# A change to a kernel

A Trainium2 kernel in raw Bass. Each change is traced through the code before it is run; then its result is given, and at the end why.

## The inputs

From the reference program:

~~~python
D_MODEL = 1024
BATCH = 1
SEQ = 128
DEPTH = 2
DEC_BATCH = 1
DEC_SEQ = 256
PAST_LEN = 128
F32 = jnp.float32
GRID_W = 64
ROPE_THETA = 10000.0
NORM_EPS = 1e-6
NEG_BIG = -1e30
LOG_TINY = 1e-30
Q_BLOCK = 128
N_EVEN = (DEPTH + 1) // 2
N_ODD = DEPTH // 2
SWA_HEADS = 8
SWA_KV_HEADS = 2
SWA_GROUP = SWA_HEADS // SWA_KV_HEADS
SWA_HEAD_DIM = 64
SWA_WIDTH = SWA_HEADS * SWA_HEAD_DIM
SWA_WINDOW = 128
SWA_BLOCK = 128
HGRN_HEADS = 4
HGRN_KEY_DIM = 128
HGRN_VAL_DIM = 128
HGRN_WIDTH = HGRN_HEADS * HGRN_KEY_DIM
HGRN_CHUNK = 64
EVEN_SIZES = (SWA_WIDTH, SWA_KV_HEADS * SWA_HEAD_DIM, SWA_KV_HEADS * SWA_HEAD_DIM,
              HGRN_WIDTH, HGRN_WIDTH, HGRN_WIDTH, HGRN_WIDTH, HGRN_WIDTH)
EVEN_SPLIT_POINTS = tuple(sum(EVEN_SIZES[:i + 1]) for i in range(len(EVEN_SIZES) - 1))
EVEN_IN_WIDTH = sum(EVEN_SIZES)
EVEN_MIX_WIDTH = SWA_WIDTH + HGRN_WIDTH
MLA_HEADS = 16
MLA_Q_RANK = 384
MLA_KV_RANK = 256
MLA_NOPE_DIM = 64
MLA_ROPE_DIM = 32
MLA_V_DIM = 64
~~~

The reference program's inputs, by name, type and shape:

~~~text
x_prompt: float32 [1, 128, 1024]
x_sample: float32 [1, 256, 1024]
c: float32 [1, 1024]
cache_swa_k: float32 [1, 1, 128, 2, 64]
cache_swa_v: float32 [1, 1, 128, 2, 64]
state_hgrn: float32 [1, 1, 2, 4, 128, 128]
cache_mla_ckv: float32 [1, 1, 128, 256]
cache_mla_krope: float32 [1, 1, 128, 32]
c_ctx: float32 [1024]
mod_w: float32 [2, 1024, 6144]
mod_b: float32 [2, 6144]
norm1_w: float32 [2, 1024]
norm2_w: float32 [2, 1024]
final_norm_w: float32 [1024]
even_w_in: float32 [1, 1024, 3328]
even_w_out: float32 [1, 1024, 1024]
swa_sink: float32 [1, 8]
hgrn_lb_fwd: float32 [1, 512]
hgrn_lb_bwd: float32 [1, 512]
hgrn_gnorm_w: float32 [1, 128]
mla_w_dq: float32 [1, 1024, 384]
mla_qnorm_w: float32 [1, 384]
mla_w_uq: float32 [1, 384, 1536]
mla_w_dkv: float32 [1, 1024, 288]
mla_kvnorm_w: float32 [1, 256]
mla_w_ukv: float32 [1, 256, 2048]
mla_w_o: float32 [1, 1024, 1024]
moe_router_group_w: float32 [2, 1024, 4]
moe_router_group_b: float32 [2, 4]
moe_router_expert_w: float32 [2, 4, 1024, 8]
moe_router_expert_b: float32 [2, 4, 8]
moe_w_gate: float32 [2, 32, 1024, 256]
moe_w_up: float32 [2, 32, 1024, 256]
moe_w_down: float32 [2, 32, 256, 1024]
~~~

## The kernel

This version passes the check below. Parts that the changes do not touch are left out, as marked.

~~~python
import concourse.bass as bass
from concourse import mybir
from contextlib import ExitStack
P = 128
D = 1024
DC = D // P
NT = 3
TOK = NT * P
HEADS, KVH, HD = 8, 2, 64
GH = 4
QKV = (HEADS + 2 * KVH) * HD
MH, QR, KVR, RD, ND, VD = 16, 384, 256, 32, 64, 64
EXPERTS, GROUPS, PER = 32, 4, 8
FF = 256
BANKS = 8
# ... lines 16 to 22 left out
SLOT = 4096
LEVELS = [64, 32, 16, 8, 4, 2, 1]
# ... lines 25 to 31 left out
def attention_groups(layer):
    return [(g, t) for g in range(2 if layer == 0 else 4) for t in range(NT)]
def key_tiles(t):
# ... lines 35 to 49 stand in the diff
MOD_AFTER = ({0: ((), (11,)), 1: ((), (12,)), 2: ((), (13,)), 3: ((), (14,)), 4: ((), (15,)), 5: ((14, 15), ())},
             {0: ((), (16,)), 2: ((), (17,)), 4: ((), (18,)), 5: ((), (19,)), 6: ((), (20,)), 7: ((), (21,)),
              8: ((), (22,)), 9: ((), (23,))})
LEVELS_AFTER_GROUP = {2: (0, 1), 4: (2,), 5: (3,), 6: (4,), 8: (5,), 9: (6,), 10: (DIAG,)}
def mod_behind(n):
    return MOD_FIRST + n
# ... lines 56 to 59 left out
def matmul_jobs():
    jobs = []
    def add(key, eng):
        jobs.append((key, eng))
    def values(first, end):
        for kt in range(first, end):
# ... lines 66 to 106 left out
    def to_features(kind, layer, t):
        for k in range(2):
            add((kind, layer, t, k), "v" if k else "a")
    def modulation(n):
        if turned_before(n) is not None:
            add(("modT", turned_before(n)), "v")
        add(("mod", n), "v")
    def late(turned, made):
        for n in turned:
            add(("modT", n), "v")
# ... lines 117 to 122 left out
        for k in range(2):
            add(("h2B", layer, t, k), "a")
# ... lines 125 to 130 stand in the diff
        modulation(n)
    add(("modT", MOD_FIRST - 1), "v")
    for layer in range(2):
        if layer == 0:
            for n, b in enumerate(WIN_ORDER):
                kind, block = ("qff", b - 2) if 2 <= b < 5 else ("qkv", b) if b < 2 else ("vg", b - 5)
                for i in range(GH if kind == "qff" else NT):
                    add((kind, block, i), "a")
                    levels = LEVELS_AFTER_GROUP.get(NT * (n - 3) + i, ()) if n >= 3 else ()
                    if 0 in levels:
                        for t in range(NT):
                            add(("far", t), "a")
# ... lines 143 to 150 left out
        else:
            for t in range(NT):
                to_features("hT", layer, t)
# ... lines 154 to 168 left out
        to_features("h2T", layer, 0)
        project(layer, 2)
        add(("router", layer, 0), "v")
        to_features("h2T", layer, 1)
# ... lines 173 to 175 left out
        to_features("h2T", layer, 2)
# ... lines 177 to 181 left out
def build(nc, I, O, mod_dram, h2_dram, *y_dram):
# ... lines 183 to 186 left out
    number = {key: n for n, (key, _) in enumerate(jobs)}
# ... lines 188 to 192 left out
    with ExitStack() as ctx:
        def sb(name, shape, dt=f32):
            return ctx.enter_context(nc.sbuf_tensor(name, shape, dt))
        def sem(name):
            return ctx.enter_context(nc.semaphore(name))
        X = sb("X", [P, NT, D])
        hT = sb("hT", [P, DC, TOK])
        GATE = sb("GATE", [P, 2, 2, D])
        MODC = sb("MODC", [P, 2, 4, DC, 2])
        NW = sb("NW", [P, 4, DC])
# ... lines 203 to 212 left out
        banks = [ctx.enter_context(nc.psum_tensor(f"bank{i}", [P, 512], f32)) for i in range(BANKS)]
# ... lines 214 to 337 left out
        ktab = sb("ktab", [P, P + PAIRS + 2 * EXPERTS + 2 * NT])
        ident_in = sem("ident_in")
        normw_in = sem("norm_weights_in")
# ... lines 341 to 347 stand in the diff
        weight_in = [sem(f"weight_in{i}") for i in range(RING)]
        modbias_in = [sem(f"modbias_in{i}") for i in range(2)]
        slot_used = [sem(f"slot_used{i}") for i in range(RING)]
        bank_filled = sem("bank_filled")
# ... lines 352 to 402 left out
        def add_block(key, src, shape, slot):
            turn_of.append(slot_of.count(slot))
            slot_of.append(slot)
            blocks.append((key, src, shape))
# ... lines 407 to 423 stand in the diff
            if n + 2 < nwin:
                big_block(n + 2)
        for m in range(mod_behind(nwin), 16):
            mod_block(m, (1, 0, 2, 1, 0)[m - mod_behind(nwin)])
        for n in range(2):
            add_block(("wout", 0, n), rows(I["even_w_out"][0], DC)[:, :, n * 512:n * 512 + 512], (DC, 512), 2 - n)
        add_block(("dkv",), rows(I["mla_w_dkv"][0], DC), (DC, KVR + RD), 0)
        add_block(("dq",), rows(I["mla_w_dq"][0], DC), (DC, QR), 1)
        add_block(("ukv",), rows(I["mla_w_ukv"][0], 2), (2, 2048), 2)
        for n in range(2):
            add_block(("uq", n), rows(I["mla_w_uq"][0], 3)[:, :, n * 768:n * 768 + 768], (3, 768), n)
        for m in range(16, MODS):
            if m == 22:
                add_block(("wout", 1, 0), rows(I["mla_w_o"][0], DC)[:, :, 0:512], (DC, 512), 2)
            mod_block(m, (0, 0, 1, 0, 1, 0, 1, 0)[m - 16])
        add_block(("wout", 1, 1), rows(I["mla_w_o"][0], DC)[:, :, 512:1024], (DC, 512), 1)
        blockno = {key: n for n, (key, _, _) in enumerate(blocks)}
        first1 = blockno[("dkv",)]
        def block_view(key):
            n = blockno[key]
            c, w = blocks[n][2]
            return RINGB[:, slot_of[n], 0:c * w].rearrange("p (c n) -> p c n", c=c)
        def weights_arrived(eng, key):
            n = blockno[key]
            eng.wait_ge(weight_in[slot_of[n]], 16 * (turn_of[n] + 1))
        def filled(eng, key):
            n = number[key]
            eng.wait_ge(bank_filled, n + 1)
            return banks[n % BANKS]
        def emptied_now(eng, key):
            n = number[key]
            eng.wait_ge(emptied[jobs[n][1]], drains[n])
# ... lines 456 to 470 left out
        def token_banks(layer, t):
            first = number[("hT", 1, t, 0)] if layer == 0 else 2 * t
            return [(first + n) % BANKS for n in range(2)]
# ... lines 474 to 479 left out
        def _(sp):
            over = [None]
            def load(n):
                if turn_of[n]:
                    sp.wait_ge(slot_used[slot_of[n]], turn_of[n])
                key, src, (c, w) = blocks[n]
                sp.dma_start(block_view(key), src).then_inc(weight_in[slot_of[n]], 16)
                if key[0] == "mod":
                    load_bias(key[1])
            def load_bias(m):
                if m == 0:
                    sp.wait_ge(bias_cleared, 1)
                if m >= 2:
# ... lines 493 to 499 stand in the diff
                B = PAIRS * layer
                def load_pair(i):
                    q = i % SETS
                    gu, dn = pair_gu(q), pair_dn(q)
                    half = SLOT // 4
                    halves = ((0, half), (half, 2 * half)) if i == SETS else ((0, 2 * half),)
# ... lines 506 to 566 left out
        def _(pool):
# ... lines 568 to 574 left out
            def spread_gate(layer, part):
                for par in range(2):
                    pool.wait_ge(modrow_out[par], 32 * (2 * layer + part + 1))
                for g in range(2):
                    src = mod_dram[layer, g:g + 1, (part * 3 + 2) * D:(part * 3 + 3) * D]
                    dma(GATE[:, part, g, :], src.to_broadcast([P, D]), mod_gate_in)
            def clear_results(layer):
                pool.wait_ge(zero_made, layer + 1)
                dma(y_dram[layer].rearrange("j t d -> (j t) d").rearrange("(p r) (h d) -> p (r h) d", p=P, h=2),
                    ZERO[layer].unsqueeze(1).to_broadcast([P, 4 * NT, 512]), y_cleared)
            def router(layer):
                if layer:
                    emptied_now(pool, ("router", 0, 2))
# ... lines 588 to 591 left out
                dma(BR[:, 0:4], I["moe_router_group_b"][layer:layer + 1, :].to_broadcast([P, 4]), router_in)
                dma(BR[:, 4:36], I["moe_router_expert_b"][layer].rearrange("g e -> (g e)").unsqueeze(0).to_broadcast([P, 32]), router_in)
            def pairs(layer):
# ... lines 595 to 609 left out
                gather(1)
                for i in range(PAIRS):
                    if i + 2 < PAIRS:
# ... lines 613 to 619 stand in the diff
            dma(MASK, I["k_mask"], tables_in)
            dma(rope_cs[:], I["k_rope64"], tables_in)
            dma(rope32[:], I["k_rope32"], tables_in)
            dma(sink[:], I["swa_sink"][0:1, :].to_broadcast([P, HEADS]), tables_in)
            dma(gnw[:], I["hgrn_gnorm_w"][0:1, :].to_broadcast([P, P]), tables_in)
# ... lines 625 to 634 left out
            emptied_now(pool, ("qkv", 1, 0))
# ... lines 636 to 649 left out
            dma(qnw[:, 0:QR], I["mla_qnorm_w"][0:1, :].to_broadcast([P, QR]), l1params_in)
            dma(qnw[:, QR:QR + KVR], I["mla_kvnorm_w"][0:1, :].to_broadcast([P, KVR]), l1params_in)
# ... lines 652 to 668 left out
            dma(normw, I["final_norm_w"].unsqueeze(0).to_broadcast([P, D]), final_in)
            pool.wait_ge(stored, 16 * 6)
        @block.tensor
        def _(pe):
# ... lines 673 to 677 left out
            def bank(key):
                n = number[key]
                if n >= BANKS:
                    pe.wait_ge(emptied[jobs[n - BANKS][1]], drains[n - BANKS])
                return banks[n % BANKS]
# ... lines 683 to 688 stand in the diff
                    b = bank((kind, layer, t, k))
                    for j in range(4):
# ... lines 691 to 693 left out
            def readout_transposed(t):
                b = bank(("mixT", t))
# ... lines 696 to 698 left out
            def turned(m):
                pe.wait_ge(modrow_ready, m + 1)
                nc.tensor.transpose(bank(("modT", m))[:, 0:P], row_of(m), ident[:]).then_inc(bank_filled, 1)
            def late(turns, made):
                for m in turns:
                    turned(m)
                for m in made:
                    modulation(m)
            def modulation(m):
                if turned_before(m) is not None:
                    turned(turned_before(m))
                key = ("mod", m)
                weights_arrived(pe, key)
                w = block_view(key)
                out = bank(key)
# ... lines 714 to 718 left out
                used(key, key)
            def used(key, block):
                pe.wait_ge(bank_filled, number[key] + 1)
                pe.sem_inc(slot_used[slot_of[blockno[block]]], 1)
            def values(first, end):
                kv = block_view(("ukv",)).rearrange("p c (h n) -> p c h n", h=MH)
                for kt in range(first, end):
                    for k in range(2):
                        out = bank(("val", kt, k))
                        contract(out[:, :], lambda c: CKVT[:, c, kt * P:(kt + 1) * P],
                                 lambda c: kv[:, c, 8 * k:8 * k + 8, ND:], 2).then_inc(bank_filled, 1)
            def far_levels():
                for lv in range(2):
                    new_input()
                for t in range(NT):
                    out = bank(("far", t))
# ... lines 735 to 786 left out
            def attention(layer):
                groups = attention_groups(layer)
                def queries_keys(g):
# ... lines 790 to 792 left out
                    for i in range(2):
                        key = ("kT", g, i)
# ... lines 795 to 817 left out
                def scores(n):
# ... lines 819 to 827 left out
                    if layer == 0:
                        for i, hs in enumerate(score_heads(layer, t)):
                            out = bank(("score", layer, n, i))
                            for j, h in enumerate(hs):
                                half = slice(64 * (h % 2), 64 * (h % 2) + 64)
# ... lines 833 to 836 left out
                    else:
                        for h in range(4):
                            half = slice(64 * (h % 2), 64 * (h % 2) + 64)
# ... lines 840 to 845 left out
                    if masked:
                        far = 3 if t == 1 else 2
# ... lines 848 to 967 left out
            def pairs(layer):
# ... lines 969 to 1006 left out
                def down(i):
# ... lines 1008 to 1011 left out
                    for n in range(2):
                        for c in range(2):
                            for e in range(2):
                                last = nc.tensor.matmul(banks[5 + n][64 * e:64 * e + 64, :], ACTT[:, c, 64 * e:64 * e + 64],
# ... lines 1016 to 1024 left out
            def place(layer):
                B = PAIRS * layer
                pe.wait_ge(hot_ready, layer + 1)
                for t in range(NT):
                    for k in range(LAST):
                        for n, b in enumerate(token_banks(layer, t)):
                            pe.wait_ge(y_copied, B + PAIRS if k or b in (5, 6) else B + PAIRS - 1)
                            y = (YS, YLAST)[k][:, n * 512:(n + 1) * 512]
                            last = nc.tensor.matmul(banks[b][:, :], HOT[:, k, t * P:(t + 1) * P], y,
                                                    start=(k == 0), stop=(k == LAST - 1))
                    last.then_inc(placed, 1)
            def every_expert(layer):
                F = fb[layer]
                with pe.If(over[0]):
                    pe.wait_ge(pairs_over, layer + 1)
                    with pe.Fori(0, EXPERTS // 2) as i:
                        for q in range(2):
                            pe.wait_ge(F[f"gu_in{q}"], 32 + 32 * i)
                            for f in range(2):
                                pe.wait_ge(F["act_ready"], 2 * q + f + 1 + 4 * i)
                                for g in range(2):
                                    last = contract(banks[2 * g + f][:, 0:TOK], lambda c: every_gu[:, g, c, f::2],
                                                    lambda c: hT[:, c, :], DC)
# ... lines 1048 to 1050 left out
                            for j in range(6):
                                n, t = divmod(j, NT)
                                k = 6 * q + j
                                pe.wait_ge(F["y_emptied"], k + 1 + 12 * i)
                                contract(banks[4 + k % 4][:, :], lambda c: AT[:, q, c, t * P:(t + 1) * P],
                                         lambda c: every_dn[:, c, n * 512:(n + 1) * 512], 2).then_inc(F["y_done"], 1)
# ... lines 1057 to 1069 stand in the diff
            for layer in range(2):
                if layer == 0:
                    new_input()
                else:
                    for t in range(NT):
                        new_input()
                        transposed("hT", 1, t)
                    for t in range(NT):
                        for k in range(2):
                            emptied_now(pe, ("hT", 1, t, k))
                if layer == 0:
                    for nth, b in enumerate(WIN_ORDER):
                        weights_arrived(pe, ("win", b))
                        w = block_view(("win", b))
                        if b in (0, 1, 5, 6):
                            for t in range(NT):
                                key = ("qkv", b, t) if b < 2 else ("vg", b - 5, t)
                                out = bank(key)
                                contract(out[:, 0:blocks[blockno[("win", b)]][2][1]],
                                         lambda c: hT[:, c, t * P:(t + 1) * P], lambda c: w[:, c, :], DC)\
                                    .then_inc(bank_filled, 1)
                                if t == NT - 1:
                                    used(key, ("win", b))
                                levels = LEVELS_AFTER_GROUP.get(NT * (nth - 3) + t, ())
                                if 0 in levels:
                                    far_levels()
                                elif levels:
                                    near_level(levels[0])
# ... lines 1098 to 1103 stand in the diff
                            used(key, ("win", b))
                        modulation(mod_behind(nth))
                    pe.wait_ge(tables_in, 16 * 8)
                    new_input()
                    for t in range(NT):
                        out = bank(("qT", t))
# ... lines 1110 to 1112 left out
                    for k in range(2):
                        out = bank(("kT0", k))
# ... lines 1115 to 1117 left out
                    emptied_now(pe, ("qT", 2))
                    emptied_now(pe, ("kT0", 1))
                    attention(0)
                else:
                    for b, nm, n in ((1, "dkv", KVR + RD), (0, "dq", QR)):
                        weights_arrived(pe, (nm,))
                        w = block_view((nm,))
                        for t in range(NT):
                            out = bank(("dqkv", b, t))
                            contract(out[:, 0:n], lambda c: hT[:, c, t * P:(t + 1) * P], lambda c: w[:, c, :], DC)\
# ... lines 1128 to 1130 left out
                    for k in range(2):
                        out = bank(("ckvT", k))
# ... lines 1133 to 1137 left out
                    out = bank(("krT",))
# ... lines 1139 to 1141 left out
                    emptied_now(pe, ("krT",))
                    weights_arrived(pe, ("ukv",))
                    values(0, 2)
                    new_input()
                    for t in range(NT):
                        out = bank(("cqT", t))
# ... lines 1148 to 1150 left out
                    emptied_now(pe, ("cqT", NT - 1))
# ... lines 1152 to 1159 left out
        def _(act):
# ... lines 1161 to 1172 left out
            def emptied_by_me(ins):
                ins.then_inc(emptied["a"], 1)
            nc.scalar.preload_act_table_set("natural_log_exp_and_others")
            def norm(t, now=False):
                if not now:
                    go()
# ... lines 1179 to 1191 stand in the diff
                                               scale=MODC[:, layer, 2 * which + 1, c, g:g + 1],
                                               bias=MODC[:, layer, 2 * which, c, g:g + 1])
                emptied_by_me(ins)
            def back(layer, t):
                for k in range(2):
                    b = filled(act, ("h2B", layer, t, k))
                    emptied_by_me(nc.scalar.activation(MIX[:, t, k * 512:(k + 1) * 512], b[:, :], ACT.Copy))
                emptied_now(act, ("h2B", layer, t, 1))
                act.dma_start(h2_dram[t * P:(t + 1) * P, :], MIX[:, t, :]).then_inc(h2_out, 16)
            def values(first, end):
                for kt in range(first, end):
                    for k in range(2):
                        bk = filled(act, ("val", kt, k))
                        emptied_by_me(nc.scalar.activation(VAL[:, kt, k * 512:(k + 1) * 512], bk[:, :], ACT.Copy))
            def attention(layer, after=None):
                groups = attention_groups(layer)
                scale = 0.125 if layer == 0 else 96 ** -0.5
                def exps(n):
# ... lines 1210 to 1216 left out
                    if n >= 2:
                        gp, tp = groups[n - 2]
                        act.wait_ge(bank_filled, number[("pT", layer, n - 2, len(key_tiles(tp)) - 1)] + 1)
# ... lines 1220 to 1223 left out
                    for h in range(4):
# ... lines 1225 to 1228 left out
                        b = banks[number[("score", layer, n, i)] % BANKS]
                        src = b[:, j * nk:(j + 1) * nk]
                        ins = nc.scalar.activation(pr[:, h, :], src, ACT.Exp, bias=nb[:, h:h + 1], scale=scale,
                                                   accum_out=rs[:, h:h + 1])
                        if h == share[i][-1]:
                            emptied_by_me(ins)
                def results(n):
                    g, t = groups[n]
                    b = filled(act, ("pv", layer, n))
                    emptied_by_me(nc.scalar.activation(hT[:, 2 * g:2 * g + 2, t * P:(t + 1) * P],
                                                       b[:, 0:2 * P].rearrange("p (j n) -> p j n", j=2), ACT.Copy))
                def queries_keys(g):
                    if g >= 2:
                        act.wait_ge(bank_filled, number[("score", 1, 3 * (g - 2) + 2, 3)] + 1)
# ... lines 1243 to 1260 left out
                for n, (g, t) in enumerate(groups):
# ... lines 1262 to 1268 left out
                    for i in range(min(TURNED_BY_SCALAR[layer], len(key_tiles(t)))):
                        b = filled(act, ("pT", layer, n, i))
                        if n >= len(pt):
                            act.wait_ge(bank_filled, number[("pv", layer, n - len(pt))] + 1)
# ... lines 1273 to 1276 left out
            def pairs(layer):
                B = PAIRS * layer
                def gate_silu(i):
                    act.wait_ge(gu_filled, B + i + 1)
                    at_least(act, act_made, B + i)
                    nc.scalar.activation(GE, banks[2 + i % 2][:, 0:FF], ACT.Silu).then_inc(gate_ready, 1)
                def copy_x(i):
                    act.wait_ge(xt_filled, B + i + 1)
                    nc.scalar.activation(XGT[:, 0:4, :], banks[0][:, :].rearrange("p (c n) -> p c n", c=4), ACT.Copy)\
                        .then_inc(xt_ready["a"], 1)
                def copy_act(i):
                    act.wait_ge(actt_filled, B + i + 1)
                    at_least(act, y_filled, B + i)
                    nc.scalar.activation(ACTT, banks[4][:, 0:2 * P].rearrange("p (f n) -> p f n", f=2), ACT.Copy)\
# ... lines 1291 to 1297 left out
            def every_expert(layer):
                F = fb[layer]
                with act.If(over[0]):
                    act.wait_ge(pairs_over, layer + 1)
                    with act.Fori(0, EXPERTS // 2) as i:
                        for q in range(2):
                            for f in range(2):
                                act.wait_ge(F["gu_done"], 2 * q + f + 1 + 4 * i)
                                act.wait_ge(F["act_ready"], 2 * q + f + 1 + 4 * i)
                                nc.scalar.activation(EE[:, f, :], banks[f][:, 0:TOK], ACT.Silu)\
# ... lines 1308 to 1317 left out
            act.wait_ge(tokens_in, 32)
            act.wait_ge(cond_ready, 1)
# ... lines 1320 to 1326 stand in the diff
            nc.scalar.activation(lbs[:, 3, :, :], lbs[:, 2, :, :], ACT.Ln, scale=float(2.0 ** 60))
            done(nc.scalar.activation(lbs[:, 4, :, :], lbs[:, 1, :, :], ACT.Ln, scale=-1.0, bias=1.0))
            for layer in range(2):
                if layer:
                    norm(0)
                    norm(1)
                    modulated("hT", 1, 0)
                    norm(2)
                    modulated("hT", 1, 1)
                    modulated("hT", 1, 2)
                if layer == 0:
                    def one_less(t):
                        link(nc.scalar.activation(t, t, ACT.Exp, scale=-1.0))
                        done(nc.scalar.activation(t, t, ACT.Ln, bias=1.0))
                    for d in range(2):
                        for h in range(GH):
                            bk = filled(act, ("qff", d + 1, h))
                            emptied_by_me(nc.scalar.activation(FORGET[d][:, h * TOK:(h + 1) * TOK], bk[:, 0:TOK], ACT.Copy))
                        emptied_now(act, ("qff", d + 1, GH - 1))
# ... lines 1346 to 1348 left out
                        for h in range(GH):
                            hs = slice(h * TOK, (h + 1) * TOK)
                            ins = nc.scalar.activation(TD[d][:, hs], FORGET[d][:, hs], ACT.Abs, bias=lbs[:, 5, d, h:h + 1])
                        link(ins)
                        one_less(TD[d])
                    for h in range(GH):
                        bk = filled(act, ("qff", 0, h))
                        emptied_by_me(nc.scalar.activation(QH[:, h, :], bk[:, 0:TOK], ACT.Silu))
# ... lines 1357 to 1361 left out
                    for n, b in enumerate((0, 1, 5, 6)):
                        for t in range(NT):
                            key = ("qkv", b, t) if b < 2 else ("vg", b - 5, t)
                            bk = filled(act, key)
                            if b < 2:
                                w = 512 if b == 0 else 256
                                emptied_by_me(nc.scalar.activation(QKVt[:, t, 512 * b:512 * b + w], bk[:, 0:w], ACT.Copy))
                            else:
                                emptied_by_me(nc.scalar.activation((VV, GG)[b - 5][:, t, :], bk[:, :],
                                                                   ACT.Silu if b == 6 else ACT.Copy))
# ... lines 1372 to 1389 left out
                    def recurrence(n):
                        if n < 4:
                            bk = filled(act, ("kdT", n))
                            if n:
                                act.wait_ge(bank_filled, number[("state", n - 1)] + 1)
# ... lines 1395 to 1439 left out
        def _(dve):
# ... lines 1441 to 1457 left out
            def emptied_by_me(ins):
                ins.then_inc(emptied["v"], 1)
# ... lines 1460 to 1462 left out
            def to_features(kind, layer, t):
                b = filled(dve, (kind, layer, t, 1))
                emptied_by_me(v.tensor_copy(hT[:, 4:8, t * P:(t + 1) * P], b[:, :].rearrange("p (c n) -> p c n", c=4)))
            def modulated(kind, layer, t):
                which, g = (1 if kind == "h2T" else 0), (0 if t == 0 else 1)
                b = filled(dve, (kind, layer, t, 1))
                for c in range(4, 8):
                    ins = v.tensor_scalar(hT[:, c, t * P:(t + 1) * P], b[:, (c - 4) * P:(c - 3) * P],
                                          MODC[:, layer, 2 * which + 1, c, g:g + 1], MODC[:, layer, 2 * which, c, g:g + 1],
                                          ALU.mult, ALU.add)
                emptied_by_me(ins)
            def attention(layer, after=None):
# ... lines 1475 to 1511 left out
                for n, (g, t) in enumerate(groups):
# ... lines 1513 to 1524 left out
                    for i in range(TURNED_BY_SCALAR[layer], len(key_tiles(t))):
                        b = filled(dve, ("pT", layer, n, i))
                        if n >= len(pt):
                            dve.wait_ge(bank_filled, number[("pv", layer, n - len(pt))] + 1)
# ... lines 1529 to 1532 left out
            def queries_keys(g):
# ... lines 1534 to 1538 left out
                if g >= 2:
                    dve.wait_ge(bank_filled, number[("score", 1, 3 * (g - 2) + 2, 3)] + 1)
# ... lines 1541 to 1558 left out
            def residual(layer, t):
# ... lines 1560 to 1562 left out
                for n in range(2):
                    cs = slice(n * 512, (n + 1) * 512)
# ... lines 1565 to 1671 left out
            def pairs(layer):
                B = PAIRS * layer
                def activate(i):
                    dve.wait_ge(gate_ready, B + i + 1)
                    at_least(dve, actt_filled, B + i)
                    v.tensor_tensor(ACTV, banks[2 + i % 2][:, FF:2 * FF], GE, ALU.mult).then_inc(act_made, 1)
# ... lines 1678 to 1681 left out
                def copy_y(i):
# ... lines 1683 to 1686 left out
                    for n in range(2):
                        cs = slice(n * 512, (n + 1) * 512)
                        ins = v.scalar_tensor_tensor(out=y[:, cs], in0=banks[5 + n][:, :], scalar=SHARE[:, i:i + 1], in1=GS[:, cs],
                                                     op0=ALU.mult, op1=ALU.mult)
                    ins.then_inc(y_copied, 1)
                def copy_x(i):
                    dve.wait_ge(xt_filled, B + i + 1)
                    v.tensor_copy(XGT[:, 4:8, :], banks[1][:, :].rearrange("p (c n) -> p c n", c=4)).then_inc(xt_ready["v"], 1)
# ... lines 1695 to 1720 left out
            def add_placed(layer, t):
                dve.wait_ge(placed, NT * layer + t + 1)
                for n, b in enumerate(token_banks(layer, t)):
                    cs = slice(n * 512, (n + 1) * 512)
                    ins = v.tensor_tensor(X[:, t, cs], X[:, t, cs], banks[b][:, :], ALU.add)
                link(ins)
                dve.sem_inc(to_act, 1)
            def every_expert(layer):
# ... lines 1729 to 1734 left out
                with dve.If(over[0]):
# ... lines 1736 to 1739 left out
                    with dve.Fori(0, EXPERTS // 2) as i:
                        for q in range(2):
                            for f in range(2):
                                n = 2 * q + f
                                dve.wait_ge(F["gate_done"], n + 1 + 4 * i)
                                v.tensor_tensor(AT[:, q, f, :], banks[2 + f][:, 0:TOK], EE[:, f, :], ALU.mult)\
                                    .then_inc(F["act_ready"], 1)
                            for j in range(6):
# ... lines 1748 to 1752 left out
                                v.scalar_tensor_tensor(out=ys, in0=banks[4 + k % 4][:, :], scalar=OVER[:, t, bass.ds(2 * i + q, 1)],
# ... lines 1754 to 1757 left out
                        chain(v.tensor_tensor(X[:, t, :], X[:, t, :], YACC[:, t, :], ALU.add))
                dve.sem_inc(experts_over, 1)
# ... lines 1760 to 1773 stand in the diff
                for m in made:
                    modulation(m)
            def modulation(m):
                if turned_before(m) is not None:
                    turned(turned_before(m))
                bk = filled(dve, ("mod", m))
                dve.wait_ge(modbias_in[m % 2], 32 * (m // 2 + 1))
                if m >= 2:
                    if is_gate(m - 2):
                        dve.wait_ge(modrow_out[m % 2], 32 * (2 * ((m - 2) // 12) + (1 if (m - 2) % 12 > 6 else 0) + 1))
                    else:
                        dve.wait_ge(bank_filled, number[("modT", m - 2)] + 1)
                v.tensor_tensor(row_of(m), bk[:, 0:P], bias_of(m), ALU.add).then_inc(modrow_ready, 1)
                dve.wait_ge(modrow_ready, m + 1)
# ... lines 1788 to 1793 stand in the diff
                v.memset(iota[:, 8 + j:9 + j], float(64 + j))
            get()
            link(v.tensor_scalar(cond1[:], cond1[:], 1.0, None, ALU.add))
            link(v.reciprocal(cond1[:], cond1[:]))
            v.tensor_tensor(cond[:, :, 0:2], cond1[:].rearrange("p g c -> p c g"), cond2[:].rearrange("p g c -> p c g"), ALU.mult)\
                .then_inc(cond_ready, 1)
            for m in range(MOD_EARLY):
# ... lines 1801 to 1806 stand in the diff
                to_features("hT", 0, t)
# ... lines 1808 to 1816 stand in the diff
            feed(ins)
            v.memset(ZERO[0], 0.0).then_inc(zero_made, 1)
            dve.wait_ge(lb_in, 32)
# ... lines 1820 to 1829 left out
            for layer in range(2):
                if layer:
# ... lines 1832 to 1836 left out
                    modulated("hT", 1, 0)
# ... lines 1838 to 1840 left out
                    modulated("hT", 1, 1)
                    normalised(2)
                    modulated("hT", 1, 2)
                if layer == 0:
# ... lines 1845 to 1847 left out
                    for d in range(2):
# ... lines 1849 to 1853 left out
                        for h in range(GH):
                            hs = slice(h * TOK, (h + 1) * TOK)
# ... lines 1856 to 1865 left out
                        for h in range(GH):
                            hs = slice(h * TOK, (h + 1) * TOK)
                            ins = v.scalar_tensor_tensor(out=GK[:, d, hs], in0=GK[:, d, hs], scalar=lbs[:, 4, d, h:h + 1],
# ... lines 1869 to 1871 left out
                    def exponents(lv):
# ... lines 1873 to 1876 left out
                        half = LEVELS[lv]
# ... lines 1878 to 1957 left out
                    for u, (d, t) in enumerate(UNITS):
# ... lines 1959 to 1961 left out
                        ins = v.tensor_tensor(KDEC[u].rearrange("p (h n) -> p h n", h=GH), end.to_broadcast([P, GH, P]), gk, ALU.subtract)
# ... lines 1963 to 1976 left out
                    for d in range(2):
                        qi = QI[d].rearrange("p t (h n) -> p t h n", h=GH)
                        ins = v.tensor_tensor(qi, qi, QH.rearrange("p h (t n) -> p t h n", t=NT)[:, 1:NT], ALU.mult)
# ... lines 1980 to 1987 left out
                    def recurrence(n):
                        if 1 <= n <= 4:
# ... lines 1990 to 1998 left out
                            for h in range(GH):
                                hs = slice(h * P, (h + 1) * P)
                                ins = v.scalar_tensor_tensor(out=ST[:, 2 + u, hs], in0=ST[:, u - 2, hs], scalar=decay[:, u - 2, h:h + 1],
# ... lines 2002 to 2013 left out
                else:
# ... lines 2015 to 2022 left out
                    def compressed(b, lo, n):
                        get()
                        for t in range(NT):
                            r = small[:, 48 + 3 * b + t:49 + 3 * b + t]
                            ins = v.scalar_tensor_tensor(out=CQ[:, t, lo:lo + n], in0=CQ[:, t, lo:lo + n], scalar=r,
# ... lines 2028 to 2075 left out
                dve.wait_ge(modc_ready, 2 * layer + 2)
# ... lines 2077 to 2149 left out
    arrays, I, O = {}, {}, []
    for name, a in given.items():
        arrays[f"in_{name}"] = a
        I[name] = nc.dram_tensor(f"in_{name}", a.shape, mybir.dt.from_np(a.dtype), kind="ExternalInput").ap()
# ... lines 2154 to 2160 left out
~~~

## The check

Each version is built for the chip and then run in the instruction-level simulator with its race detector on. The run must end, and the outputs must be finite and agree with the reference within bounds. A version can fail by a data race, a semaphore race, a deadlock, NaN or inf, wrong values, a read of memory that it has not written, or a refusal by the build. The simulator fills memory that was never written with NaN and refuses most reads of bytes that still belong to an earlier tile.

## Change 1, to the kernel above

~~~diff
--- before.py
+++ after.py
@@ -35,15 +35,22 @@
     return [0] if t == 0 else [1, 2, 3]
 MODS = 24
 MOD_FIRST = 4
-MOD_EARLY = 3
+MOD_EARLY = 2
 def is_gate(n):
     return n % 12 // 2 in (2, 5)
 def column_of(n):
-    m = n % 12 // 2
-    return m if m < 2 else m - 1
+    if n % 12 < MOD_FIRST:
+        return n % 2
+    return n % 12 // 2 - 1
+def half_of(n):
+    return n % 12 // 2 if n % 12 < MOD_FIRST else n % 2
+def columns_of(n):
+    b = (0, 2, 1, 3)[n % 12] if n % 12 < MOD_FIRST else n % 12
+    return slice(512 * b, 512 * b + 512)
 def turned_before(n):
-    m = n - (1 if n < MOD_FIRST else 2)
-    return m if m >= (0 if n < MOD_FIRST else MOD_FIRST) and n not in (16, 17) and not is_gate(m) else None
+    if n < MOD_FIRST:
+        return n - 1 if n % 2 else None
+    return n - 2 if n - 2 >= MOD_FIRST and n not in (16, 17) and not is_gate(n - 2) else None
 WIN_ORDER = (3, 4, 2, 0, 1, 5, 6)
 TURNED_BY_SCALAR = (1, 2)
 MOD_LATE = 12
@@ -125,6 +132,7 @@
     for n in range(MOD_EARLY):
         modulation(n)
     add(("norms",), "v")
+    add(("modT", MOD_EARLY - 1), "v")
     for t in range(NT):
         to_features("hT", 0, t)
     for n in range(MOD_EARLY, MOD_FIRST):
@@ -341,7 +349,9 @@
         lb_in = sem("lower_bounds_in")
         final_in = sem("final_norm_in")
         bias_cleared = sem("bias_cleared")
+        bank_cleared = sem("bank_cleared")
         modc_ready = sem("modulation_columns_ready")
+        modc_half = sem("modulation_columns_half_ready")
         tables_in = sem("tables_in")
         cond_in = sem("cond_in")
         tokens_in = sem("tokens_in")
@@ -407,17 +417,18 @@
         def rows(ap, chunks):
             return ap.rearrange("(c p) n -> p c n", c=chunks)
         def mod_block(n, slot=2):
-            b = n % 12
-            add_block(("mod", n), I["mod_w"][n // 12].rearrange("(p c) n -> p c n", c=DC)[:, :, b * 512:b * 512 + 512], (DC, 512), slot)
+            add_block(("mod", n), I["mod_w"][n // 12].rearrange("(p c) n -> p c n", c=DC)[:, :, columns_of(n)], (DC, 512), slot)
         WIN = [(0, 512), (512, 768), (768, 1280), (1280, 1792), (1792, 2304), (2304, 2816), (2816, 3328)]
-        for n in range(MOD_FIRST):
-            mod_block(n, (2, 0, 1, 2)[n])
         win = rows(I["even_w_in"][0], DC)
         nwin = len(WIN_ORDER)
         def big_block(n):
             lo, hi = WIN[WIN_ORDER[n]]
             add_block(("win", WIN_ORDER[n]), win[:, :, lo:hi], (DC, hi - lo), n % 2)
+        mod_block(0, 2)
+        mod_block(1, 1)
         big_block(0)
+        mod_block(2, 2)
+        mod_block(3, 1)
         big_block(1)
         for n in range(nwin):
             mod_block(mod_behind(n))
@@ -493,7 +504,7 @@
                     sp.wait_ge(modrow_ready, m - 1)
                 if m == MOD_LATE:
                     sp.wait_ge(out_ready, 1)
-                bias = I["mod_b"][m // 12, m % 12 * 512:m % 12 * 512 + 512].rearrange("(j n) -> j n", n=P)
+                bias = I["mod_b"][m // 12, columns_of(m)].rearrange("(j n) -> j n", n=P)
                 for g in range(2):
                     sp.dma_start(bias_of(m)[g:g + 97:32, :], bias).then_inc(modbias_in[m % 2], 16)
             def pairs(layer):
@@ -613,7 +624,7 @@
                         gather(i + 2)
                     if i < PUTS:
                         scatter(i)
-            weights_arrived(pool, ("win", WIN_ORDER[0]))
+            weights_arrived(pool, ("mod", MOD_FIRST - 1))
             for d, nm in enumerate(("hgrn_lb_fwd", "hgrn_lb_bwd")):
                 with nc.allow_non_contiguous_dma(reason="512 values, once"):
                     dma(lbc[:, d, :], I[nm][0].rearrange("(h p) -> p h", p=P), lb_in)
@@ -683,6 +694,14 @@
             def contract(out, lhs, rhs, chunks):
                 for c in range(chunks):
                     last = nc.tensor.matmul(out, lhs(c), rhs(c), start=(c == 0), stop=(c == chunks - 1))
+                return last
+            def half_contract(key, k):
+                n = number[key]
+                out = bank(key) if k == 0 else banks[n % BANKS]
+                w = block_view(("win", WIN_ORDER[0]))
+                h = key[2]
+                for c in range(4 * k, 4 * k + 4):
+                    last = nc.tensor.matmul(out[:, 0:TOK], w[:, c, h * P:(h + 1) * P], hT[:, c, :], start=(c == 0), stop=(c == DC - 1))
                 return last
             def transposed(kind, layer, t):
                 for k in range(2):
@@ -1057,13 +1076,21 @@
                     pe.wait_ge(F["y_emptied"], 6 * EXPERTS + 4)
             pe.wait_ge(cond_ready, 1)
             pe.wait_ge(ident_in, 16)
+            pe.wait_ge(bank_cleared, 1)
             for m in range(MOD_EARLY):
                 modulation(m)
             pe.wait_ge(normw_in, 32)
             nc.tensor.transpose(bank(("norms",))[:, 0:32], nwrow[0:32, :], ident[0:32, 0:32]).then_inc(bank_filled, 1)
+            turned(MOD_EARLY - 1)
             for t in range(NT):
                 new_input()
                 transposed("hT", 0, t)
+            first = WIN_ORDER[0]
+            weights_arrived(pe, ("win", first))
+            for t in range(NT):
+                emptied_now(pe, ("hT", 0, t, 0))
+            for h in range(GH):
+                half_contract(("qff", first - 2, h), 0)
             for m in range(MOD_EARLY, MOD_FIRST):
                 modulation(m)
             turned(MOD_FIRST - 1)
@@ -1098,6 +1125,9 @@
                         else:
                             for h in range(GH):
                                 key = ("qff", b - 2, h)
+                                if nth == 0:
+                                    half_contract(key, 1).then_inc(bank_filled, 1)
+                                    continue
                                 out = bank(key)
                                 contract(out[:, 0:TOK], lambda c: w[:, c, h * P:(h + 1) * P], lambda c: hT[:, c, :], DC)\
                                     .then_inc(bank_filled, 1)
@@ -1179,13 +1209,12 @@
                 link(nc.scalar.activation(MIX[:, t, :], X[:, t, :], ACT.Square, scale=D ** -0.5, accum_out=small[:, t:t + 1]))
                 link(nc.scalar.activation(small[:, 4 + t:5 + t], small[:, t:t + 1], ACT.Ln, bias=small[:, 62:63]))
                 done(nc.scalar.activation(small[:, 8 + t:9 + t], small[:, 4 + t:5 + t], ACT.Exp, scale=-0.5))
-            def to_features(kind, layer, t):
-                b = filled(act, (kind, layer, t, 0))
-                emptied_by_me(nc.scalar.activation(hT[:, 0:4, t * P:(t + 1) * P],
-                                                   b[:, :].rearrange("p (c n) -> p c n", c=4), ACT.Copy))
             def modulated(kind, layer, t):
                 which, g = (1 if kind == "h2T" else 0), (0 if t == 0 else 1)
-                act.wait_ge(modc_ready, 2 * layer + which + 1)
+                if kind == "hT" and layer == 0:
+                    act.wait_ge(modc_half, 1)
+                else:
+                    act.wait_ge(modc_ready, 2 * layer + which + 1)
                 b = filled(act, (kind, layer, t, 0))
                 for c in range(4):
                     ins = nc.scalar.activation(hT[:, c, t * P:(t + 1) * P], b[:, c * P:(c + 1) * P], ACT.Identity,
@@ -1320,7 +1349,7 @@
             for t in range(NT):
                 norm(t, True)
             for t in range(NT):
-                to_features("hT", 0, t)
+                modulated("hT", 0, t)
             go()
             done(nc.scalar.activation(lbs[:, 0, :, :], lbs[:, 1, :, :], ACT.Exp))
             go()
@@ -1760,14 +1789,21 @@
             def turned(m):
                 l, b, q = m // 12, m % 12, column_of(m)
                 bk = filled(dve, ("modT", m))
-                emptied_by_me(v.tensor_copy(MODC[:, l, q, 4 * (b % 2):4 * (b % 2) + 4, :],
+                half = half_of(m)
+                emptied_by_me(v.tensor_copy(MODC[:, l, q, 4 * half:4 * half + 4, :],
                                             bk[:, 0:P].rearrange("p (j r) -> p j r", r=32)[:, :, 0:2]))
-                if b in (3, 9):
+                if b in (1, 3, 9):
                     emptied_now(dve, ("modT", m))
-                    nw = NW[:, l if b == 3 else 2 + l, :].unsqueeze(2).to_broadcast([P, DC, 2])
-                    v.scalar_tensor_tensor(out=MODC[:, l, q, :, :], in0=MODC[:, l, q, :, :], scalar=1.0, in1=nw,
-                                           op0=ALU.add, op1=ALU.mult).then_inc(modc_ready, 1)
-                    dve.wait_ge(modc_ready, 2 * l + (1 if b == 9 else 0) + 1)
+                    cs = slice(0, DC) if b == 9 else slice(4 * half, 4 * half + 4)
+                    nw = NW[:, 2 + l if b == 9 else l, cs].unsqueeze(2)
+                    ins = v.scalar_tensor_tensor(out=MODC[:, l, q, cs, :], in0=MODC[:, l, q, cs, :], scalar=1.0,
+                                                 in1=nw.to_broadcast([P, DC if b == 9 else 4, 2]), op0=ALU.add, op1=ALU.mult)
+                    if b == 1:
+                        ins.then_inc(modc_half, 1)
+                        dve.wait_ge(modc_half, l + 1)
+                    else:
+                        ins.then_inc(modc_ready, 1)
+                        dve.wait_ge(modc_ready, 2 * l + (1 if b == 9 else 0) + 1)
             def late(turns, made):
                 for m in turns:
                     turned(m)
@@ -1788,6 +1824,7 @@
                 dve.sem_inc(emptied["v"], 1)
             v.memset(modbias, 0.0).then_inc(bias_cleared, 1)
             v.memset(cond[:], 0.0)
+            v.memset(banks[number[("far", NT - 1)] % BANKS][:, :], 0.0).then_inc(bank_cleared, 1)
             v.memset(small[:, 62:63], EPS)
             for j in range(8):
                 v.memset(iota[:, j:j + 1], float(j))
@@ -1801,6 +1838,7 @@
                 modulation(m)
             b = filled(dve, ("norms",))
             emptied_by_me(v.tensor_copy(NW[:].rearrange("p n c -> p (n c)"), b[:, 0:32]))
+            turned(MOD_EARLY - 1)
             for t in range(NT):
                 normalised(t)
             for t in range(NT):
@@ -1808,9 +1846,8 @@
             for m in range(MOD_EARLY, MOD_FIRST):
                 modulation(m)
             turned(MOD_FIRST - 1)
-            emptied_now(dve, ("hT", 0, 2, 0))
             emptied_now(dve, ("hT", 0, 2, 1))
-            for c in range(DC):
+            for c in range(4, DC):
                 for g, ts in enumerate((slice(0, P), slice(P, TOK))):
                     ins = v.tensor_scalar(hT[:, c, ts], hT[:, c, ts], MODC[:, 0, 1, c, g:g + 1], MODC[:, 0, 0, c, g:g + 1],
                                           ALU.mult, ALU.add)
~~~

### Trace

1. The hunks in order.
   - `MOD_EARLY` 3→2; new `column_of`, `half_of`, `columns_of`, `turned_before`, which permute modulation blocks 0..3 of each layer.
   - Jobs: `("modT", MOD_EARLY - 1)` is added after `("norms",)`.
   - Semaphores `bank_cleared` and `modc_half`.
   - Ring order and slots of the first blocks; the `mod_b` slice.
   - The Pool wait moves to `("mod", 3)`.
   - PE: `half_contract`, the `bank_cleared` wait, `turned(1)`, early half contractions, and a second half in the `qff` branch.
   - ACT: `to_features` is removed, `modulated` waits `modc_half`.
   - DVE: `turned` by halves, memset of one PSUM bank, `turned(1)`, in-place modulation only for c 4..7.

2. Job numbers. New list: mod0=0, modT0=1, mod1=2, norms=3, modT1=4, hT(0,t,k)=5..10, mod2=11, modT2=12, mod3=13, modT3=14, first qff=15..18. The old list was mod0, modT0, mod1, modT1, mod2, norms, six hT, modT2, mod3, modT3, also 15 entries. For n≥4 `turned_before` is as before, so numbers from 15 on are unchanged, `token_banks` included. PE order is modulation 0, 1 (with turn 0), norms, `turned(1)`, hT, modulation 2, turn 2, mod3, `turned(3)`. It matches, and so does the DVE order, so the `drains` counts fit.

3. Open accumulations. Could the k=0 halves be damaged by later jobs before k=1? They sit in banks 15%8=7, then 0, 1, 2. Jobs 11..14, issued between, use banks 3, 4, 5, 6. A `start` clears bits only in its own bank, as the Trainium skill's PSUM page says, so each group keeps its bits. k=1 uses c=4..7 with start False and `stop` at c=7, in `banks[n % BANKS]`. The first halves do not increment `bank_filled`; the second do, once each, after job 14. Nothing else takes banks 7, 0, 1, 2 until job 23, so counter and banks agree.

4. Bank waits in k=0. `bank(key)` waits for jobs 7, 8, 9, 10, on "a", "v", "a", "v". DVE makes jobs 8 and 10 in `to_features`, before `modulation(2)`; ACT makes 7 and 9 in `modulated`. ACT needs `modc_half` 1, made by DVE `turned(1)`, which needs PE `turned(1)`, issued before the hT transposes. No cycle. Jobs 11..14 then wait for norms, modT1, hT00 and hT01, all emptied by then.

5. Operands of k=0: `hT[:, c, :]` for c 0..3, all tokens. Writer is ACT `modulated("hT", 0, t)`, last of four activations increments `emptied["a"]`. PE has `emptied_now(pe, ("hT", 0, t, 0))` for t=0,1,2 first. DVE now writes only c 4..7, disjoint bytes. `weights_arrived(pe, ("win", first))` covers the ring. The data is final: c 0..3 are modulated once, by ACT, and the DVE loop starts at 4.

6. Operands of k=1: DVE waits `emptied_now(("hT", 0, 2, 1))`, modulates c 4..7, `feed(ins)`; PE has `new_input()` at layer 0 start. Was the removed `("hT", 0, 2, 0)` wait needed? It protected c 0..3, which DVE no longer touches here; later contractions read ACT's half under the PE waits of step 5.

7. Column algebra. n=0: cols 0:512, column 0, half 0. n=1: b=2, cols 1024:1536, column 1, half 0. n=2: b=1, cols 512:1024, column 0, half 1. n=3: cols 1536:2048, column 1, half 1. Weights and bias both use `columns_of`. For n=6..9 `half_of` is n%2, columns 2, 2, 3, 3, as before. Layer 1: 12..15 repeat the pattern; turns 12 and 13 come with modulations 14 and 15, and turns 14, 15 by `MOD_AFTER`.

8. `turned(1)`: the copy to MODC column 1 half 0, then `emptied_now(modT1)`. The "v" count includes modT0 and norms, so NW and column 0 half 0 have landed before the in-place op and hence before `modc_half` 1. The op has shapes [P,4,2] throughout. ACT reads exactly columns 0 and 1, c 0..3. `turned(3)` scales only 4..7, so the first half is not scaled twice. b=9 keeps the full slice and NW row 2+l. `turned(13)` waits `modc_half` 2 = l+1; `turned(15)` brings `modc_ready` to 3, which layer 1's `modulated` awaits.

9. Row reuse: DVE modulation 2 waits for modT0 (job 1), 3 for modT1 (4), 4 for modT2, 5 for modT3; all exist. Bias of m=2 waits `modrow_ready` 1, m=3 waits 2.

10. Ring. Blocks: mod0 s2, mod1 s1, win3 s0, mod2 s2 turn 1, mod3 s1 turn 1, win4 s1 turn 2, mod4 s2 turn 2. PE releases slot 1 after mod1, mod3, win4 and slot 2 after mod0, mod2: same order. Is there a cycle? mod2 needs mod0 released; mod3 needs mod1; win4 needs mod3's contraction, which needs the token transposes. The calling order of `load` on SP is left out; for the first five blocks the waits reach no further than mod1, as before. Only block 5 now waits past the token work. No printed line shows a token load behind it.

11. Pool waits `weight_in[1]` ≥ 32 for mod3. Turn 1 starts only after mod1 is used, so no other increment can meet 32. mod3's load depends on mod1's row alone, not on the `lb` or table DMAs that follow.

12. The memset bank. far jobs: 15-18, mod4=19, 20-23, mod5=24, 25-28, mod6=29, qkv 30-32, far 33..35. The last is bank 3. Formerly hT filled banks 6, 7, 0, 1, 2, 3 across 512 columns; now 5, 6, 7, 0, 1, 2. Only bank 3 loses its full write, and the memset replaces it, so a later wide read finds no fresh NaN. It is an fp32 VectorE write to PSUM, legal; PE's `wait_ge(bank_cleared, 1)` precedes its first matmul, so no collision.

13. ACT's removed `to_features` has no remaining printed caller. Identity with [P,1] scale and bias is the form already used for layer 1; the Trainium skill's ScalarE page lists such cheap functions in every set. The g choice (t==0) equals the old slices 0:P and P:TOK.

14. Weighing. No printed access lacks an order, and no bank or counter disagrees. The riskiest new access is the PE reading ACT's modulated half of `hT` ahead of `new_input()`, closed by the three `emptied_now(pe, ("hT", 0, t, 0))` waits; the open groups are closed by disjoint banks. The remaining doubt is the unseen SP order. The forecast is that the version passes.

Verdict before the run: it passes the check (chance of passing: 88 in 100).

### Result

The version passed the check. It also gave the right result on a Trainium2 chip.

## Why change 1 passed

A near version read memory that it had not written, or went out of bounds:

~~~text
RuntimeError: Attempt to read data for psum tensor bank3 (id: 4) accessed memory that's partially uninitialized
~~~

From that version to this one:

~~~diff
--- before.py
+++ after.py
@@ -350,4 +350,5 @@
         final_in = sem("final_norm_in")
         bias_cleared = sem("bias_cleared")
+        bank_cleared = sem("bank_cleared")
         modc_ready = sem("modulation_columns_ready")
         modc_half = sem("modulation_columns_half_ready")
@@ -1076,4 +1077,5 @@
             pe.wait_ge(cond_ready, 1)
             pe.wait_ge(ident_in, 16)
+            pe.wait_ge(bank_cleared, 1)
             for m in range(MOD_EARLY):
                 modulation(m)
@@ -1823,4 +1825,5 @@
             v.memset(modbias, 0.0).then_inc(bias_cleared, 1)
             v.memset(cond[:], 0.0)
+            v.memset(banks[number[("far", NT - 1)] % BANKS][:, :], 0.0).then_inc(bank_cleared, 1)
             v.memset(small[:, 62:63], EPS)
             for j in range(8):
~~~

The fragile place is bank 3. Before the change the six `hT` jobs were 6 to 11 and filled 512 columns of banks 6, 7, 0, 1, 2 and 3. With `MOD_EARLY` at 2 they are jobs 5 to 10, in banks 5, 6, 7, 0, 1 and 2. The `far` jobs remain 33, 34 and 35, in banks 1, 2 and 3, so the last one loses its earlier full write. The printed earlier users of bank 3 write less: job 3 (`norms`) 32 columns, job 27 (`qff`) 384; the matmuls of jobs 11 and 19 (`mod`) are left out, and only 128 columns of their banks are read. By these counts columns 384 to 511 stay unwritten.

The near version lacks only the `bank_cleared` lines, and its message names `bank3` as "partially uninitialized". The reading instruction is likely the wide read of `("far", NT - 1)`; that read is left out.

`v.memset(banks[number[("far", NT - 1)] % BANKS][:, :], 0.0)` writes the whole bank, and `pe.wait_ge(bank_cleared, 1)` puts it before every matmul. The deciding rule is the checker's, seen in the message: bytes copied out of a PSUM bank must have been written. The PSUM skill page adds that `first_mm` clears bits, not data, so the zeros survive later groups in the unwritten columns.

The trace in hindsight. The forecast was right, and step 12 decided it: it recounted the `far` jobs to bank 3 and gave the memset its purpose. Step 11 is false in "mod3's load depends on mod1's row alone": the load waits `slot_used[1]` ≥ 1, raised after mod1's bank is filled, and on SP it stands behind mod2's load and that block's bias wait, `modrow_ready` ≥ 1. Step 10 rested on the left-out order of SP's loads; the pass settles that this order does not deadlock. Step 12's "later wide read" is left out too, and the near version's message supports it.

To carry over. When a change shifts job numbers that pick PSUM banks round-robin, list for each bank the widest write before each wide read, since a read may have relied on an unrelated earlier job having filled the bank.
